# A change to a kernel

A Trainium2 kernel in Tile for eight cores. Each change is traced through the code before it is run; then its result is given, and at the end why.

## The inputs

From the reference program:

~~~python
D_MODEL = 1024
BATCH = 1
SEQ = 1024
DEPTH = 1
D_MIX = D_MODEL
CONV_WIDTH = D_MIX // 2
CONV_K = 3
RWKV_HEAD = 64
RWKV_WIDTH = D_MIX - CONV_WIDTH
RWKV_HEADS = RWKV_WIDTH // RWKV_HEAD
DECAY_LORA = max(32, int(round(1.8 * math.sqrt(RWKV_WIDTH) / 32)) * 32)
AAA_LORA = max(32, int(round(1.8 * math.sqrt(RWKV_WIDTH) / 32)) * 32)
GATE_LORA = max(32, int(round(0.6 * RWKV_WIDTH ** 0.8 / 32)) * 32)
RWKV_COLS = 3 * RWKV_WIDTH + DECAY_LORA + AAA_LORA + GATE_LORA
IN_COLS = 3 * CONV_WIDTH + RWKV_COLS
D_FF = 128 * ((8 * D_MODEL // 3 + 127) // 128)
MACARON_W = 0.5
NORM_EPS = 1e-6
GN_EPS = 64e-5
N_ADA = 9
kernel_name = "hybrid_conv_rwkv7_macaron_adaln"
_first_inputs = setup_float32
~~~

The reference program's inputs, by name, type and shape, before any split over the cores:

~~~text
x: bfloat16 [1, 1024, 1024]
c: bfloat16 [1, 1024]
w_ada: bfloat16 [1, 1024, 9216]
b_ada: bfloat16 [1, 9216]
ffn1_g_pre: bfloat16 [1, 1024]
ffn1_w1: bfloat16 [1, 1024, 2816]
ffn1_w3: bfloat16 [1, 1024, 2816]
ffn1_w2: bfloat16 [1, 2816, 1024]
ffn1_g_post: bfloat16 [1, 1024]
mix_g_pre: bfloat16 [1, 1024]
w_in: bfloat16 [1, 1024, 3232]
conv_w: bfloat16 [1, 3, 512]
mu_shift: bfloat16 [1, 1696]
w0: bfloat16 [1, 512]
w_up: bfloat16 [1, 32, 512]
a0: bfloat16 [1, 512]
a_up: bfloat16 [1, 32, 512]
g_up: bfloat16 [1, 96, 512]
k_k: bfloat16 [1, 512]
k_a: bfloat16 [1, 512]
r_k: bfloat16 [1, 8, 64]
ln_x_w: bfloat16 [1, 512]
ln_x_b: bfloat16 [1, 512]
w_out: bfloat16 [1, 1024, 1024]
mix_g_post: bfloat16 [1, 1024]
ffn2_g_pre: bfloat16 [1, 1024]
ffn2_w1: bfloat16 [1, 1024, 2816]
ffn2_w3: bfloat16 [1, 1024, 2816]
ffn2_w2: bfloat16 [1, 2816, 1024]
ffn2_g_post: bfloat16 [1, 1024]
~~~

## The kernel

This version passes the check below. Parts that the changes do not touch are left out, as marked.

~~~python
import math
import numpy as np
import concourse.bass as bass
from concourse import mybir
bf = mybir.dt.bfloat16
f32 = mybir.dt.float32
i32 = mybir.dt.int32
AF = mybir.ActivationFunctionType
OP = mybir.AluOpType
AX = mybir.AxisListType
RG = [list(range(8))]
KAPPA = math.exp(-0.5)
EPS = 1e-6
GN_EPS = 64e-5
MAGIC = float(0x5F3759DF)
ET = mybir.EngineType
MANUAL = {ET.PE, ET.SP, ET.Pool}
def input_shard_spec():
    M = ("core_a", "core_b", "hbm")
    last2 = (None, M)
    return {
        "c": last2,
# ... lines 23 to 42 left out
    ident = np.eye(128)
    ones = np.ones((128, 128))
# ... lines 45 to 52 left out
class Plan:
    def __init__(self):
        self.free = {"T": 0.0, "V": 0.0, "S": 0.0, "G": 0.0}
        self.ready = {}
        self.step = 0.0
    def note(self, eng, op, args, kw):
# ... lines 59 to 78 left out
        self.free[eng] = t + cost
        done = t + cost + (0.13 if eng == "T" else 0.2)
        self.ready[out.name] = max(done, self.ready.get(out.name, 0.0))
        if eng in "VS":
            self.step = max(self.step, done)
    def exchange(self, dst, src, dur):
        t = max(self.free["G"], self.ready.get(src.name, 0.0)) + 0.4
        self.free["G"] = t + dur
        self.ready[dst.name] = t + dur
        self.step = max(self.step, t + dur)
class Noted:
    def __init__(self, plan, eng, raw, last=None):
        self._p, self._e, self._r, self._l = plan, eng, raw, last
    def __getattr__(self, op):
        f = getattr(self._r, op)
        def call(*args, **kw):
            ins = f(*args, **kw)
            if self._l is not None and op == "matmul":
                self._l["mm"] = ins
            self._p.note(self._e, op, args, kw)
            return ins
        return call
def run_streams(gens, loader, plan, windows, prio):
    live = [[g, 0.0, None, h] for h, g in enumerate(gens)]
    ld = [loader, 0.0, None, False]
    def now():
        return plan.free["T"]
    def advance(s):
        s[2] = None
        plan.step = 0.0
        try:
            step = next(s[0])
        except StopIteration:
            return False
        if callable(step):
            s[2] = step
        elif s is ld:
            s[1] = now() + step[1]
        else:
            s[1] = max(now(), plan.step) if step[1] else now()
        return True
    def free(t):
        for a, b in windows:
            if a <= t < b:
                return free(b)
        return t
    while live:
        while ld is not None and (ld[2] is None or ld[2]()) and free(max(ld[1], now())) <= now():
            if not advance(ld):
                ld = None
        able = [s for s in live if s[2] is None or s[2]()]
        due = [s for s in able if s[1] <= now()]
        if not due:
            times = [s[1] for s in able]
            if ld is not None and (ld[2] is None or ld[2]()):
                times.append(free(max(ld[1], now())))
            assert times, "streams wait for each other"
            plan.free["T"] = max(now(), min(times))
            continue
        due.sort(key=lambda s: prio[s[3]])
        if not advance(due[0]):
            live.remove(due[0])
def kernel(tc, ins, outs):
    import ml_dtypes
    nc = tc.nc
    out = outs[0]
    plan = Plan()
    last = {"mm": None}
    V, S, G, T = (Noted(plan, e, r, last) for e, r in zip("VSGT", (nc.vector, nc.scalar, nc.gpsimd, nc.tensor)))
    I = {k: v for k, v in ins.items()}
    cnp = _consts().astype(ml_dtypes.bfloat16)
    cdram = nc.inline_tensor(cnp, name="kconsts")
    smask_np = np.ones((128, 256), np.float32)
    smask_np[:, ::64] = 0.0
    mdram = nc.inline_tensor(smask_np, name="kscanmask")
    pid = nc.partition_id()
    with (
        tc.sbuf_pool(name="pc", bufs=1) as pc,
        tc.sbuf_pool(name="pw", bufs=1) as pw,
        tc.sbuf_pool(name="p1", bufs=1) as p1,
        tc.sbuf_pool(name="p2", bufs=2) as p2,
        tc.psum_pool(name="pup", bufs=2) as pup,
        tc.psum_pool(name="py", bufs=1) as py,
        tc.psum_pool(name="pch", bufs=1) as pch,
        tc.psum_pool(name="pmx", bufs=4) as pmx,
        tc.manual_schedule(engines=MANUAL),
    ):
        def gate(load, behind):
            tc.add_manual_dep(
                load.ins, behind.ins.name,
                mybir.DependencyInfo(mybir.DependencyClass.Sync, mybir.DependencyReason.DATA), reason="load order")
        cst = pc.tile([128, cnp.shape[1]], bf, name="cst")
        vrow = pc.tile([120, 128], bf, name="vrow")
        crow = pc.tile([128, 1], bf, name="crow")
        nc.sync.dma_start(out=crow[:], in_=I["c"].rearrange("a p -> p a"))
        nc.scalar.dma_start(out=cst[:], in_=cdram[:, :])
        wada0 = pw.tile([128, 2048], bf, name="wada0", tag="w2_2")
        nc.sync.dma_start(out=wada0[:], in_=I["w_ada"][0][:, 0:2048])
        vlist = (("b_ada", 72), ("ffn1_g_pre", 8), ("ffn1_g_post", 8), ("mix_g_pre", 8),
                 ("mix_g_post", 8), ("ffn2_g_pre", 8), ("ffn2_g_post", 8))
# ... lines 179 to 183 left out
        for o_, i_ in vdma[0:2]:
            nc.sync.dma_start(out=o_, in_=i_)
        xo = []
        for h in range(2):
            xh = p1.tile([64, 1024], bf, name=f"xo{h}", tag=("raw", "rawk")[h])
            nc.sync.dma_start(out=xh[:], in_=I["x"][0][bass.ds(pid * 64 + 512 * h, 64), :])
            xo.append(xh)
        done = set()
        lock = {"y": None, "up": None}
        def now():
            return plan.free["T"]
        windows = []
        def quiet(a, b):
            windows.append((now() + a, now() + b))
        Wq = []
        def bulk(o, i):
            d = nc.sync.dma_start(out=o, in_=i)
            if now() > 1.0:
                gate(d, last["mm"])
        def load_up(pre):
            w1 = pw.tile([128, 8, 352], bf, name="w1", tag="w1")
            w3 = pw.tile([128, 8, 352], bf, name="w3", tag="w3")
            W[pre] = (w1, w3)
            for w, nm in ((w1, "_w1"), (w3, "_w3")):
                v = I[pre + nm][0].rearrange("(k p) c -> p k c", p=128)
                bulk(w[:, 0:4, :], v[:, 0:4, :])
                yield 0.0, 1.15
                bulk(w[:, 4:8, :], v[:, 4:8, :])
                yield 0.0, 1.15
        def load_down(pre, m):
            src = I[pre + "_w2"][0].rearrange("(r q) c -> q r c", q=352)
            mt = 128 if m < 2 else 96
            t = pw.tile([128, 8, 1024], bf, name=f"w2_{m}", tag=f"w2_{m}")
            W.setdefault(pre + "_w2", []).append(t)
            for hh in range(4):
                bulk(t[:mt, 2 * hh:2 * hh + 2, :], src[128 * m:128 * m + mt, 2 * hh:2 * hh + 2, :])
                yield 0.0, 1.6 if m < 2 else 1.2
            done.add((pre, m))
        W = {}
        for _ in load_up("ffn1"):
            pass
        w_in = pc.tile([128, 8, 6, 64], bf, name="w_in")
        w_lo = pc.tile([128, 8, 160], bf, name="w_lo")
        PRr = pc.tile([16, 128], bf, name="PRr")
        G.memset(PRr[:], 0.0)
        PF = pc.tile([128, 32], f32, name="PF")
        wup = pc.tile([64, 64], bf, name="wup")
        gup = pc.tile([96, 64], bf, name="gup")
        smask = pc.tile([128, 256], f32, name="smask")
        def loader():
            yield from load_down("ffn1", 0)
            yield from load_down("ffn1", 1)
            wada1 = pw.tile([128, 7168], bf, name="wada1", tag="x_sb")
            W["ada"] = wada1
            for i in range(2):
                bulk(wada1[:, 1536 * i:1536 * i + 1536], I["w_ada"][0][:, 2048 + 1536 * i:3584 + 1536 * i])
                yield 0.0, 1.3
            done.add("wada")
            yield from load_down("ffn1", 2)
            done.add("w2_1")
            wiv = I["w_in"][0].rearrange("(k p) c -> p k c", p=128)
            bulk(w_lo[:], wiv[:, :, 3072:3232])
            done.add("wlo")
            yield 0.0, 1.8
            for j in (4, 0, 3, 2, 5, 1):
                bulk(w_in[:, :, j, :], wiv[:, :, bass.ds(pid * 64 + 512 * j, 64)])
                yield 0.0, 0.75
            for i in range(2):
                bulk(wada1[:, 3072 + 2048 * i:5120 + 2048 * i], I["w_ada"][0][:, 5120 + 2048 * i:7168 + 2048 * i])
                yield 0.0, 1.6
            done.add("wada2")
            yield lambda: "ada1" in done
            w_out = pw.tile([128, 8, 1024], bf, name="w_out", tag="x_sb")
            W["w_out"] = w_out
            wov = I["w_out"][0].rearrange("(t r p) c -> t p r c", t=2, p=64)
            sel = pid // 4
            for q in range(2):
                idx = sel if q == 0 else 1 - sel
                for i in range(2):
                    bulk(w_out[64 * q:64 * q + 64, 4 * i:4 * i + 4, :], wov[bass.ds(idx, 1), :, 4 * i:4 * i + 4, :].squeeze(0))
                    yield 0.0, 1.6
            yield lambda: ("ffn1_up", 0) in done and ("ffn1_up", 1) in done
            yield from load_up("ffn2")
            yield lambda: ("ffn1_down", 0) in done and ("ffn1_down", 1) in done
            for m in range(3):
                yield from load_down("ffn2", m)
        ld = loader()
        for _ in range(2):
            next(ld)
        ident, ones, onesblk, m_n16t, m_n16, m_c32, m_c64t = (cst[:, 128 * i:128 * i + 128] for i in range(7))
        m_kkr = cst[:, 896:1152]
        m_r = cst[:, 1024:1152]
        cblk = cst[:, 1152:1280]
        zeros = pc.tile([128, 512], bf, name="zeros")
        G.memset(zeros[:], 0.0)
        dmu = pc.tile([128, 2, 2, 128], bf, name="dmu")
        dcv = pc.tile([128, 3, 128], bf, name="dcv")
        rkblk = pc.tile([128, 128], bf, name="rkblk")
        R3 = 64.0 / 9.0
        def rsqrt(x, shape, key):
            y = p2.tile(shape, f32, name="rs_y" + key)
            a = p2.tile(shape, f32, name="rs_a" + key)
            V.tensor_scalar(y[:].bitcast(i32), x.bitcast(i32), -0.5, MAGIC, OP.mult, OP.add)
            V.tensor_tensor(a[:], y[:], y[:], OP.mult)
            V.tensor_tensor(a[:], a[:], x, OP.mult)
            V.scalar_tensor_tensor(a[:], a[:], -10.0 / 3.0, a[:], OP.add, OP.mult)
            V.scalar_tensor_tensor(y[:], a[:], 5.0, y[:], OP.add, OP.mult)
            return y
        def ones_sum(sq, mul, n=64):
            ss = pmx.tile([128, n], f32, name="ss", tag="mx")
            for k in range(8):
                T.matmul(ss[:], ones, sq[:, k, :], start=k == 0, stop=k == 7)
            v = p2.tile([128, n], f32, name="ssv" + str(n))
            V.tensor_scalar(v[:], ss[:], R3 * mul / 1024.0, R3 * EPS, OP.mult, OP.add)
            return rsqrt(v[:], [128, n], "m" + str(n))
        def bc(ap):
            return ap.unsqueeze(2).to_broadcast([128, 8, 64])
        def bt_(r):
            return r.unsqueeze(1).to_broadcast([128, 8, 64])
        def post(yp, hprev, g, mul, name):
            sq = p2.tile([128, 8, 64], bf, name="sq")
            S.activation(sq[:], yp[:], AF.Square)
            t1 = p2.tile([128, 8, 64], f32, name="t1")
            V.tensor_tensor(t1[:], yp[:], bc(g), OP.mult)
            yield 0.0, 0.7
            r = ones_sum(sq, mul)
            V.tensor_tensor(t1[:], t1[:], bt_(r[:]), OP.mult)
            hn = p2.tile([128, 8, 64], f32, name=name)
            V.tensor_tensor(hn[:], t1[:], hprev[:], OP.add)
            yield 0.3, 3.8
            return hn
        def pre(hn, s, sh):
            quiet(2.5, 6.0)
            sq = p2.tile([128, 8, 64], bf, name="sq")
            S.activation(sq[:], hn[:], AF.Square)
            hs = p2.tile([128, 8, 64], f32, name="t1")
            V.tensor_tensor(hs[:], hn[:], bc(s), OP.mult)
            yield 0.0, 0.7
            r = ones_sum(sq, 1.0)
            u = p2.tile([128, 8, 64], bf, name="u_own")
            V.tensor_tensor(hs[:], hs[:], bt_(r[:]), OP.mult)
            V.tensor_tensor(u[:], hs[:], bc(sh), OP.add)
            yield 0.3, 3.8
            return u
        def gather_u(u):
            uT = p2.tile([128, 8, 512], bf, name="uT")
            dst = uT[:].rearrange("p k (r f) -> p k r f", r=8)
            with tc.collective(replica_groups=RG, shared_outs=[uT[:]], sems=1) as cc:
                (rv,) = cc.sems
                inc = cc.remote_dma_broadcast_einops(dst, u[:], remote_sem=rv, repeat="R p k f -> S p k R f")
                cc.wait_inc(rv, inc, acquire=[uT[:]])
            plan.exchange(uT[:], u[:], 4.4)
            return uT
        th = pc.tile([128, 1], f32, name="c_th")
        cond = pc.tile([128, 1], bf, name="cond")
# ... lines 339 to 341 left out
        vec = pc.tile([128, 120], f32, name="vec")
        ada = pc.tile([128, 72], f32, name="ada")
        def ada_send(w, b0, b1, key):
            n = b1 - b0
            pa = pmx.tile([128, n], f32, name="pa" + key, tag="mx")
            for b in range(b0, b1):
                T.matmul(pa[:, b - b0:b - b0 + 1], w[:, 128 * (b - b0):128 * (b - b0) + 128], cond[:], start=True, stop=True)
            mine = pc.tile([128, n], f32, name="adam" + key)
            V.tensor_copy(mine[:], pa[:])
            every = p1.tile([128, 8, n], f32, name="adae" + key, tag="adae" if key == "0" else "lt")
            with tc.collective(replica_groups=RG, shared_outs=[every[:]], sems=1) as cc:
                (rv,) = cc.sems
                inc = cc.remote_dma_broadcast_einops(every[:], mine[:], remote_sem=rv, repeat="R p f -> S p R f")
                cc.wait_inc(rv, inc, acquire=[every[:]])
            plan.exchange(every[:], mine[:], 1.4)
            return every
        def ada_recv(every, b0, b1):
            V.tensor_reduce(ada[:, b0:b1], every[:].rearrange("p r f -> p f r"), AX.X, OP.add)
            V.tensor_tensor(ada[:, b0:b1], ada[:, b0:b1], vec[:, b0:b1], OP.add)
        ev0 = ada_send(wada0, 0, 16, "0")
        pv = pmx.tile([128, 80], bf, name="pv", tag="mx")
        T.transpose(pv[:], vrow[0:80, :], ident[0:80, 0:80])
        V.tensor_copy(vec[:, 0:80], pv[:, 0:80])
        h0 = []
        sq0 = p1.tile([128, 8, 2, 64], bf, name="sq0", tag="lt")
        for h in range(2):
            po = pmx.tile([128, 8, 64], bf, name="po", tag="mx")
            for k in range(8):
                T.transpose(po[:, k, :], xo[h][:, 128 * k:128 * k + 128], ident[0:64, 0:64])
            hT = pc.tile([128, 8, 64], bf, name=f"h0_{h}")
            sqa = S.activation(sq0[:, :, h, :], po[:], AF.Square)
            V.tensor_copy(hT[:], po[:])
            h0.append(hT)
        def adma(out, in_):
            gate(nc.scalar.dma_start(out=out, in_=in_), sqa)
        def two(ap):
            return ap.unsqueeze(1).to_broadcast([ap.shape[0], 2, 64])
        def row(a, b):
            return PRr[a:b, :].rearrange("p (t c) -> p t c", t=2)
# ... lines 381 to 395 left out
        S1 = pc.tile([128, 8], f32, name="S1")
        V.scalar_tensor_tensor(S1[:], ada[:, 8:16], 1.0, vec[:, 72:80], OP.add, OP.mult)
        u1 = []
        for h in range(2):
            u = p2.tile([128, 8, 64], bf, name="u_own")
            hs = p2.tile([128, 8, 64], f32, name="t1")
            V.tensor_tensor(hs[:], h0[h][:], bt_(r0_[:, 64 * h:64 * h + 64]), OP.mult)
            V.tensor_tensor(hs[:], hs[:], bc(S1[:]), OP.mult)
            V.tensor_tensor(u[:], hs[:], bc(ada[:, 0:8]), OP.add)
            u1.append(gather_u(u))
        gv = pc.tile([128, 64], f32, name="gv")
        G1, S2, H2, G2, S3, H3, G3 = (gv[:, 8 * i:8 * i + 8] for i in range(7))
        def pf(i):
            return PF[:, i:i + 1]
        def params():
            pp = pmx.tile([128, 16], bf, name="pp", tag="mx")
            T.transpose(pp[:], PRr[:], ident[0:16, 0:16])
            V.tensor_copy(PF[:, 0:16], pp[:])
            V.tensor_scalar(PF[:, 16:18], PF[:, 0:2], 0.5, None, OP.mult)
# ... lines 415 to 418 left out
            for s in range(2):
                V.tensor_scalar(dmu[:, s, 0, :], ident, pf(13 + s), None, OP.mult)
                V.tensor_scalar(dmu[:, s, 1, :], ident, pf(13 + s), -1.0, OP.mult, OP.mult)
            for i in range(3):
                V.tensor_scalar(dcv[:, i, :], ident, pf(7 + i), None, OP.mult)
            V.tensor_scalar(rkblk[:], onesblk, pf(6), None, OP.mult)
            pgb = pmx.tile([128, 1], f32, name="pgb", tag="mx")
            for o in (0, 64):
                T.matmul(pgb[o:o + 64, :], gup[:], ones[0:96, 0:1], start=True, stop=True)
            V.tensor_copy(PF[:, 25:26], pgb[:])
        def vec_rest():
            pv = pmx.tile([128, 120], bf, name="pv", tag="mx")
            T.transpose(pv[:], vrow[:], ident[0:120, 0:120])
            V.tensor_copy(vec[:, 80:120], pv[:, 80:120])
        def mod_vectors(ev):
            ada_recv(ev, 16, 40)
            V.scalar_tensor_tensor(G1, ada[:, 16:24], 0.25, vec[:, 80:88], OP.mult, OP.mult)
            V.scalar_tensor_tensor(S2, ada[:, 32:40], 1.0, vec[:, 88:96], OP.add, OP.mult)
            V.tensor_copy(H2, ada[:, 24:32])
        def mod_vectors2(ev):
            ada_recv(ev, 40, 72)
            V.tensor_tensor(G2, ada[:, 40:48], vec[:, 96:104], OP.mult)
            V.scalar_tensor_tensor(S3, ada[:, 56:64], 1.0, vec[:, 104:112], OP.add, OP.mult)
            V.tensor_copy(H3, ada[:, 48:56])
            V.scalar_tensor_tensor(G3, ada[:, 64:72], 0.25, vec[:, 112:120], OP.mult, OP.mult)
        def bank_zero(ps, n):
            T.matmul(ps, zeros[:, 0:128], zeros[:, 0:n], start=True, stop=False, skip_group_check=True)
        def new_hid():
            hid = p2.tile([128, 3, 512], bf, name="hid")
            G.memset(hid[96:128, 2, :], 0.0)
            hidR = p2.tile([128, 3, 8, 64], bf, name="hidR")
            return hid, hidR
        def a2a_hid(hid, hidR, m0, m1):
            with tc.collective(replica_groups=RG, shared_outs=[hidR[:, m0:m1]], sems=1) as cc:
                (rv,) = cc.sems
                inc = cc.remote_dma_broadcast_einops(
                    hidR[:, m0:m1], hid[:, m0:m1, :].rearrange("p m (s f) -> p m s f", s=8), remote_sem=rv,
                    rearrange="R p m S f -> S p m R f")
                cc.wait_inc(rv, inc, acquire=[hidR[:, m0:m1]])
            plan.exchange(hidR[:], hid[:], 2.8)
        def up(key, uT, hid, hidR, sends, on_first=None):
            w1, w3 = W[key]
            for m in range(3):
                mt = 128 if m < 2 else 96
                ps = []
                for w in (w1, w3):
                    p = pup.tile([128, 512], f32, name="pu", tag="up")
                    for k in range(8):
                        mm = T.matmul(p[:mt, :], w[:, k, 128 * m:128 * m + mt], uT[:, k, :], start=k == 0, stop=k == 7)
                        if on_first is not None:
                            on_first(mm)
                            on_first = None
                        if k % 2 == 1:
                            yield 0.55, 0.0
                    ps.append(p)
                    if w is w1 and m == 2:
                        quiet(1.5, 4.5)
                    if w is w1:
                        tg = p2.tile([128, 512], f32, name="tg", tag="t1")
                        S.activation(tg[:mt], p[:mt], AF.Tanh, scale=0.5)
                        V.scalar_tensor_tensor(tg[:mt], tg[:mt], 1.0, p[:mt], OP.add, OP.mult)
                V.tensor_tensor(hid[:mt, m, :], tg[:mt], ps[1][:mt], OP.mult)
                for m0, m1 in sends:
                    if m1 == m + 1:
                        a2a_hid(hid, hidR, m0, m1)
        def down(key, hidR, yp, ms, zero):
            yield lambda: (key, 0) in done
            w2 = W[key + "_w2"]
            if zero:
                bank_zero(yp[:].rearrange("p k f -> p (k f)"), 512)
            for m in ms:
                mt = 128 if m < 2 else 96
                yield lambda: (key, m) in done
                for r in range(8):
                    for k in range(8):
                        T.matmul(yp[:, k, :], w2[m][:mt, r, 128 * k:128 * k + 128], hidR[:mt, m, r, :], start=False,
                                 stop=m == 2 and r == 7, skip_group_check=True)
                    yield 0.28, 0.0
        lo_own = []
        for h in range(2):
            t = pc.tile([128, 2, 64], bf, name=f"lo_own{h}")
            G.memset(t[:], 0.0)
            lo_own.append(t)
        def lora_own(u, h):
            pl = pmx.tile([128, 2, 64], f32, name="pl", tag="mx")
# ... lines 504 to 509 left out
            lg = p2.tile([128, 2, 513], bf, name="lg", tag="hidR")
            dst = lg[:, :, 1:513].rearrange("p s (r f) -> p s r f", r=8)
            with tc.collective(replica_groups=RG, shared_outs=[lg[:, :, 1:513]], sems=1) as cc:
                (rv,) = cc.sems
                inc = cc.remote_dma_broadcast_einops(dst, lo_own[h][:], remote_sem=rv, repeat="R p s f -> S p s R f")
                cc.wait_inc(rv, inc, acquire=[lg[:, :, 1:513]])
            plan.exchange(lg[:], lo_own[h][:], 2.0)
            return lg
        state = {"S": None, "praw": None, "pr": None, "lt": None}
        def n4(ap):
            return ap.rearrange("p (n c) -> p n c", n=4)
        def je(ap):
            return ap.rearrange("p (j e) c -> p j e c", e=2)
        def m4(m, n=4):
            return m.unsqueeze(1).to_broadcast([128, n, 128])
        def mixer(uT, lg, h):
            st = state
            def seq(name):
                return lambda: h == 0 or (name, 0) in done
# ... lines 529 to 531 left out
            RK = pmx.tile([128, 2, 256], f32, name="RK", tag="mx")
            VP = pmx.tile([128, 2, 256], f32, name="VP", tag="mx")
            CC = pmx.tile([128, 2, 256], f32, name="CC", tag="mx")
            def proj(jr, dr, jc, dc):
                for q in range(2):
                    pr_, pc_ = (64, 0) if q == 0 else (0, 64)
                    for k in range(8):
                        rhs = uT[:, k, 256 * q:256 * q + 256]
                        T.matmul(dr[pr_:pr_ + 64], w_in[:, k, jr, :], rhs, start=k == 0, stop=k == 7)
                        T.matmul(dc[pc_:pc_ + 64], w_in[:, k, jc, :], rhs, start=k == 0, stop=k == 7)
                        if k % 2 == 1:
                            yield 0.25, 0.0
            tmx = p1.tile([128, 3, 257], f32, name="tmx")
            mix = p1.tile([128, 3, 256], bf, name="mix")
            carry = p2.tile([128, 3, 1], f32, name="carry")
            def shifted(i, src):
                S.activation(tmx[:, i, 1:257], src, AF.Copy, scale=pf(10 + i))
                if h == 0:
                    G.memset(tmx[64:128, i, 0:1], 0.0)
                else:
                    V.tensor_copy(tmx[64:128, i, 0:1], st["praw"][64:128, i, :])
                V.tensor_copy(tmx[0:64, i, 0:1], tmx[64:128, i, 256:257])
                V.scalar_tensor_tensor(mix[:, i, :], src, pf(20 + i), tmx[:, i, 0:256], OP.mult, OP.add)
                V.tensor_copy(carry[64:128, i, :], tmx[0:64, i, 256:257])
# ... lines 556 to 558 left out
            kraw = p1.tile([128, 256], bf, name="kraw")
            V.tensor_scalar(kraw[:], k_, pf(2), None, OP.mult)
            sqk = p1.tile([128, 256], bf, name="sqk")
# ... lines 562 to 566 left out
            ltc = p2.tile([128, 2, 1], bf, name="ltc")
            V.tensor_copy(ltc[:], lg[:, :, 512:513])
            st["lt"] = ltc
            lm = p1.tile([128, 2, 512], bf, name="lm")
            for s in range(2):
                pl = pup.tile([128, 512], f32, name="lmp", tag="up")
# ... lines 573 to 582 left out
            zw = pup.tile([128, 256], f32, name="zw", tag="up")
# ... lines 584 to 586 left out
            thw = p1.tile([128, 256], f32, name="thw")
            S.activation(thw[:], zw[:], AF.Tanh, bias=pf(16), scale=0.5)
            V.tensor_scalar(thw[:], thw[:], 1.0, None, OP.add)
            cum = p1.tile([128, 256], f32, name="cum")
            V.tensor_tensor_scan(cum[:], smask[:], thw[:], 0.0, OP.mult, OP.add)
            yield 0.2, 0.0
            pss = pmx.tile([128, 2, 2], f32, name="pss", tag="mx")
            for j in range(2):
                T.matmul(pss[:, j, :], sqk[:, 128 * j:128 * j + 128], onesblk.rearrange("p (q c) -> p q c", q=2)[:, :, 0], start=True, stop=True)
            inv4 = p1.tile([128, 2, 2], f32, name="inv4")
            V.tensor_scalar(inv4[:], pss[:], 1e-24, None, OP.max)
            V.reciprocal(inv4[:], inv4[:])
            invb = p1.tile([128, 2, 2, 64], bf, name="invb")
            V.tensor_copy(invb[:], inv4[:].unsqueeze(3).to_broadcast([128, 2, 2, 64]))
            yield 0.2, 0.0
            za = pup.tile([128, 256], f32, name="za", tag="up")
# ... lines 603 to 605 left out
            tha = p1.tile([128, 256], bf, name="tha")
            S.activation(tha[:], za[:], AF.Tanh, bias=pf(17), scale=0.5)
            ep = p1.tile([128, 4, 65], bf, name="ep")
            G.memset(ep[:, :, 0:1], 1.0)
            S.activation(ep[:, :, 1:65], n4(cum[:]), AF.Exp, scale=-0.5 * KAPPA)
            en = p1.tile([128, 256], bf, name="en")
            S.activation(en[:], cum[:], AF.Exp, scale=0.5 * KAPPA)
            aa = p1.tile([128, 256], bf, name="aa")
            S.activation(aa[:], tha[:], AF.Copy, bias=0.5, scale=0.5)
            fa = p1.tile([128, 256], bf, name="fa")
            S.activation(fa[:], tha[:], AF.Identity, bias=pf(19), scale=pf(18))
            Dx = p2.tile([128, 4], f32, name="Dx")
            S.activation(Dx[:], n4(cum[:])[:, :, 63:64].rearrange("p n c -> p (n c)"), AF.Exp, scale=-0.5 * KAPPA)
            zg = pup.tile([128, 256], f32, name="zg", tag="up")
# ... lines 620 to 622 left out
            g_ = p2.tile([128, 256], bf, name="g_")
# ... lines 624 to 628 left out
            cpre = p1.tile([128, 256], bf, name="cpre")
            S.activation(cpre[:], VP[:, 1, :], AF.Copy)
            V.tensor_tensor(aa[:], aa[:], kraw[:], OP.mult)
            pinv = pmx.tile([128, 2, 128], f32, name="pinv", tag="mx")
# ... lines 633 to 636 left out
            bt = p2.tile([128, 256], bf, name="bt")
            V.tensor_tensor(bt[:], aa[:], en[:], OP.mult)
            k2 = p1.tile([128, 256], bf, name="k2")
            V.tensor_tensor(k2[:], k_, fa[:], OP.mult)
            kt = p2.tile([128, 256], bf, name="kt")
            V.tensor_tensor(kt[:], k2[:], en[:], OP.mult)
            ar = p2.tile([128, 2, 2, 128], bf, name="ar")
            def arv(x):
                return ar[:, :, x, :].rearrange("p j (e c) -> p j e c", e=2)
# ... lines 646 to 649 left out
            dsw = p2.tile([128, 1], f32, name="dsw")
# ... lines 651 to 653 left out
            rkb = p1.tile([128, 256], bf, name="rkb")
            V.tensor_tensor(rkb[:], r_, k2[:], OP.mult)
            yield 0.0, 2.0
            XT = p1.tile([128, 4, 128], bf, name="XT0", tag="vXT0")
            X = p1.tile([128, 4, 128], bf, name="X0", tag="vX0")
            rawr = p1.tile([128, 4, 256], bf, name="rawr")
            rawk = p1.tile([128, 4, 256], bf, name="rawk")
            rawa = p1.tile([128, 4, 128], bf, name="rawa")
            for qq in range(2):
                o = slice(64 * qq, 64 * qq + 64)
                P1 = pmx.tile([128, 2, 256], f32, name="P1", tag="mx")
                A1 = pmx.tile([128, 2, 128], f32, name="A1", tag="mx")
                K1 = pmx.tile([128, 2, 256], f32, name="K1", tag="mx")
# ... lines 667 to 671 left out
                for j in range(2):
                    js = slice(128 * j, 128 * j + 128)
                    rhs = ar[o, j, :, :].rearrange("p x c -> p (x c)")
                    T.matmul(K1[:, j, :], kt[o, js], rhs, start=True, stop=True)
                b2 = slice(2 * qq, 2 * qq + 2)
                V.tensor_tensor(XT[:, b2, :], P1[:, :, 0:128], m4(m_n16t, 2), OP.mult)
                V.tensor_tensor(X[:, b2, :], A1[:], m4(m_n16, 2), OP.mult)
                S.activation(rawa[:, b2, :], A1[:], AF.Copy)
                S.activation(rawr[:, b2, :], P1[:], AF.Copy)
                S.activation(rawk[:, b2, :], K1[:], AF.Copy)
                yield 0.9, 0.0
            done.add(("prep", h))
            if h == 0:
                yield lambda: "wada2" in done
                ev2 = ada_send(W["ada"][:, 3072:7168], 40, 72, "2")
                done.add("ada1")
                mod_vectors2(ev2)
            def mm4(lhs, rhs, name, eng, add=None, scale=None):
                ps = pmx.tile([128, 4, 128], f32, name="pi", tag="mx")
                for b in range(4):
                    if add is not None:
                        T.matmul(ps[:, b, :], ident, add[:, b, :], start=True, stop=False)
                    T.matmul(ps[:, b, :], lhs[:, b, :], rhs[:, b, :], start=add is None, stop=True)
                o = p1.tile([128, 4, 128], bf, name=name, tag="v" + name.rstrip("0123456789") + str(int(name[-1]) % 2))
                if eng is S:
                    S.activation(o[:], ps[:], AF.Copy, scale=1.0 if scale is None else scale)
                elif scale is None:
                    V.tensor_copy(o[:], ps[:])
                else:
                    V.tensor_scalar(o[:], ps[:], scale, None, OP.mult)
                return o
            X2 = mm4(XT, X, "X1", V)
            X2T = mm4(X, XT, "XT1", S)
            MT = p1.tile([128, 4, 128], bf, name="MT0", tag="vMT0")
            V.tensor_tensor(MT[:], XT[:], m4(ident), OP.add)
            RBt = p2.tile([128, 4, 128], bf, name="RBt")
            G.tensor_tensor(RBt[:], rawr[:, :, 128:256], m4(m_r), OP.mult)
            KR = p2.tile([128, 4, 256], bf, name="KR")
            G.tensor_tensor(KR[:], rawk[:], m_kkr.unsqueeze(1).to_broadcast([128, 4, 256]), OP.mult)
            pT = pmx.tile([128, 3, 2, 128], bf, name="pT", tag="mx")
            pV = pmx.tile([128, 2, 128], f32, name="pV", tag="mx")
            for j in range(2):
                js = slice(128 * j, 128 * j + 128)
                for x, src in enumerate((ar[:, j, 0, :], bt[:, js], kt[:, js])):
                    T.transpose(pT[:, x, j, :], src, ident)
                T.matmul(pV[:, j, :], v_[:, js], cblk, start=True, stop=True)
            RHS = p2.tile([128, 2, 2, 128], bf, name="RHS")
            Tm = p2.tile([128, 3, 2, 128], bf, name="Tm")
            S.activation(Tm[:, 2], pV[:], AF.Copy)
            S.activation(RHS[:, :, :, 0:64].rearrange("p q j c -> p j q c"), pT[:, 0].rearrange("p j (q c) -> p j q c", q=2), AF.Copy)
            V.tensor_copy(Tm[:, 0:2], pT[:, 1:3])
            def tm(x, qq, j, rows=slice(0, 128)):
                return Tm[rows, x, j, 64 * qq:64 * qq + 64]
            yield 1.5, 0.5
            X4 = mm4(X2T, X2, "X2", V)
            X4T = mm4(X2, X2T, "XT2", S)
            MT = mm4(X2, MT, "MT1", V, add=MT)
            C32 = p1.tile([128, 4, 128], bf, name="C32")
            V.tensor_tensor(C32[:], rawa[:], m4(m_c32), OP.mult)
            yield 1.4, 0.2
            ymix = p2.tile([128, 512], bf, name="ymix")
            pr = p2.tile([128, 258], bf, name="pr")
            V.tensor_tensor(pr[:, 2:258], CC[:, 0, :], cpre[:], OP.mult)
            if h == 0:
                G.memset(pr[0:64, 0:2], 0.0)
            else:
                V.tensor_copy(pr[0:64, 0:2], st["pr"][64:128, 256:258])
            V.tensor_copy(pr[64:128, 0:2], pr[0:64, 256:258])
            st["pr"] = pr
            cpo = p1.tile([128, 256], bf, name="cpo")
            S.activation(cpo[:], CC[:, 1, :], AF.Copy)
            done.add(("conv", h))
            X8 = mm4(X4T, X4, "X3", S)
            MT = mm4(X4, MT, "MT2", V, add=MT)
            C64T = p1.tile([128, 4, 128], bf, name="C64T")
            V.tensor_tensor(C64T[:], rawr[:, :, 0:128], m4(m_c64t), OP.mult)
            pcv = pmx.tile([128, 256], f32, name="pcv", tag="mx")
# ... lines 749 to 753 left out
            MT = mm4(X8, MT, "MT3", V, add=MT)
            pk = pmx.tile([128, 4, 64], f32, name="pk", tag="mx")
            for qq in range(2):
                for j in range(2):
                    b = 2 * qq + j
                    T.matmul(pk[:, b, :], KR[:, b, 0:128], tm(2, qq, j), start=True, stop=True)
            S.activation(RHS[:].rearrange("p q j c -> p (q j) c")[:, :, 64:128], pk[:], AF.Copy)
            yield 0.8, 1.1
            pM = pmx.tile([128, 4, 128], bf, name="pM", tag="mx")
            for b in range(4):
                T.transpose(pM[:, b, :], MT[:, b, :], ident)
            M3 = p1.tile([128, 4, 128], bf, name="M3")
            V.tensor_copy(M3[:], pM[:])
            Wn = mm4(C32, MT, "T1", S, scale=-1.0)
            pbs = pmx.tile([128, 256], f32, name="pbs", tag="mx")
            T.matmul(pbs[:], rkblk[:], rkb[:], start=True, stop=True)
            bon = p2.tile([128, 256], bf, name="bon")
            V.tensor_tensor(bon[:], pbs[:], v_, OP.mult)
            yield 0.7, 1.1
            MT = mm4(M3, Wn, "MT4", V, add=MT)
# ... lines 774 to 779 left out
            nPQ = mm4(MT, R2n, "R2", V, add=R1n)
            done.add(("intra", h))
            yield 0.3, 1.1
            yield seq("mixer")
            GT = p1.tile([128, 2, 2, 64], bf, name="GT")
            H = p1.tile([128, 2, 2, 64], f32, name="H")
            for e in range(2):
                pg = pmx.tile([128, 2, 2, 64], f32, name="pg", tag="mx")
                es = slice(64 * e, 64 * e + 64)
                for qq in range(2):
                    for j in range(2):
                        b = 2 * qq + j
                        o = slice(64 * qq, 64 * qq + 64)
                        T.matmul(pg[o, 0, j, :], nPQ[es, b, 0:64], tm(0, qq, j, es), start=True, stop=False)
                        T.matmul(pg[o, 0, j, :], ident[es, es], ident[es, es], start=False, stop=True)
                        oq = qq if not (e == 1 and j == 1) else 1 - qq
                        oo = slice(64 * oq, 64 * oq + 64)
                        T.matmul(pg[oo, 1, j, :], tm(1, qq, j, es), tm(2, qq, j, es), start=True, stop=False)
                        T.matmul(pg[oo, 1, j, :], tm(0, qq, j, es), nPQ[es, b, 64:128], start=False, stop=True)
                S.activation(GT[:, :, e, :], pg[:, 0], AF.Copy)
                V.tensor_tensor(H[:, :, e, :], pg[:, 1], Dx[:].rearrange("p (j e) -> p j e", e=2)[:, :, e:e + 1].to_broadcast([128, 2, 64]), OP.mult)
            prt = pmx.tile([128, 2, 128], f32, name="prt", tag="mx")
# ... lines 802 to 805 left out
            RT = p1.tile([128, 2, 128], bf, name="RT")
            V.tensor_tensor(RT[:], prt[:], ar[:, :, 1, :], OP.add)
            yield 1.2, 1.0
            ch = pch.tile([128, 8, 64], f32, name="ch", tag="ch")
            bank_zero(ch[:].rearrange("p j c -> p (j c)"), 512)
            if st["S"] is None:
                S0 = pc.tile([128, 64], bf, name="S_init")
# ... lines 813 to 815 left out
            yn = p1.tile([128, 2, 2, 64], bf, name="yn")
            for qq in (1, 0):
                o = slice(64 * qq, 64 * qq + 64)
                pY = ch[:, 6 - 2 * qq:8 - 2 * qq, :]
                for j in range(2):
# ... lines 821 to 823 left out
                for j in range(2):
                    for e in range(2):
                        n = (1 - qq) * 4 + j * 2 + e
                        oq = qq if not (e == 1 and j == 1) else 1 - qq
                        oo = slice(64 * oq, 64 * oq + 64)
                        T.matmul(ch[oo, n % 4, :], GT[o, j, e, :], Sst[o, :], start=False, stop=True, skip_group_check=True)
                        T.matmul(pY[64 * e:64 * e + 64, j, :], RT[o, j, 64 * e:64 * e + 64], Sst[o, :], start=False, stop=True, skip_group_check=True)
                        Sn = p2.tile([128, 64], bf, name=f"Sx{n}")
                        V.scalar_tensor_tensor(Sn[oo, :], ch[oo, n % 4, :], Dx[oo, 2 * j + e:2 * j + e + 1], H[oo, j, e, :], OP.mult, OP.add)
                        Sst = Sn
                        yield 0.1, 0.4
                vv = p1.tile([128, 2], f32, name=f"vv{qq}")
                for j in range(2):
                    gj = p1.tile([128, 64], bf, name="gj")
                    S.activation(gj[:], pY[:, j, :], AF.Square, accum_out=vv[:, j:j + 1])
                V.tensor_scalar(vv[:], vv[:], R3 / 64, R3 * GN_EPS, OP.mult, OP.add)
                rs = rsqrt(vv[:], [128, 2], f"g{qq}")
                V.tensor_tensor(yn[:, :, qq, :], pY, rs[:].unsqueeze(2).to_broadcast([128, 2, 64]), OP.mult)
            st["S"] = Sst
            quiet(1.5, 6.0)
            yield 0.0, 2.5
            pyT = pmx.tile([128, 2, 128], bf, name="pyT", tag="mx")
            for j in range(2):
                T.transpose(pyT[:, j, :], yn[:, j, :, :].rearrange("p q c -> p (q c)"), ident)
            oo_ = p1.tile([128, 256], bf, name="oo_")
            S.activation(oo_[:], pyT[:].rearrange("p j c -> p (j c)"), AF.Identity, scale=pf(4), bias=pf(5))
            V.tensor_tensor(oo_[:], oo_[:], bon[:], OP.add)
            V.tensor_tensor(ymix[64:128, 0:256], oo_[64:128, :], g_[64:128, :], OP.mult)
            V.tensor_tensor(ymix[0:64, 256:512], oo_[0:64, :], g_[0:64, :], OP.mult)
            yR = p2.tile([128, 8, 64], bf, name="yR", tag="hid")
            with tc.collective(replica_groups=RG, shared_outs=[yR[:]], sems=1) as cc:
                (rv,) = cc.sems
                inc = cc.remote_dma_broadcast_einops(yR[:], ymix[:].rearrange("p (s f) -> p s f", s=8), remote_sem=rv, rearrange="R p S f -> S p R f")
                cc.wait_inc(rv, inc, acquire=[yR[:]])
            plan.exchange(yR[:], ymix[:], 2.2)
            done.add(("mixer", h))
            yield 0.2, 4.5
            return yR
        def store(hn, h):
            hb = p2.tile([128, 8, 64], bf, name="u_own")
            V.tensor_copy(hb[:], hn[:])
            yield 0.0, 0.7
            pf_ = pmx.tile([64, 8, 128], bf, name="pf_", tag="mx")
            for k in range(8):
                T.transpose(pf_[:, k, :], hb[:, k, :], ident)
            fo = p1.tile([64, 1024], bf, name="fo", tag="raw" if h == 0 else "rawk")
            S.activation(fo[:], pf_[:].rearrange("p k c -> p (k c)"), AF.Copy)
            fe = pw.tile([64, 8, 1024], bf, name="fe", tag="x_sb" if h == 0 else "w2_0")
            with tc.collective(replica_groups=RG, shared_outs=[fe[:]], sems=1) as cc:
                (rv,) = cc.sems
                inc = cc.remote_dma_broadcast_einops(fe[:], fo[:], remote_sem=rv, repeat="R p f -> S p R f")
                cc.wait_inc(rv, inc, acquire=[fe[:]])
            nc.sync.dma_start(out=out[0, 512 * h:512 * h + 512, :].rearrange("(r p) c -> p r c", p=64), in_=fe[:])
            yield 0.3, 0.0
        def take(what, h):
            yield lambda: lock[what] is None
            lock[what] = h
        def take_y(h):
            yield lambda: lock["y"] is None
            lock["y"] = h
        prio = {0: 5, 1: 6}
        def ffn(h, key, uT, sends, prios, on_first=None):
            prio[h] = prios[0]
            hid, hidR = new_hid()
            yield from take("up", h)
            yield from up(key, uT, hid, hidR, sends, on_first)
            lock["up"] = None
            done.add((key + "_up", h))
            yield 0.0, 5.5 if h == 1 else 3.5
            if key == "ffn1" and h == 0:
                yield lambda: "wada" in done
                ev1 = ada_send(W["ada"][:, 0:3072], 16, 40, "1")
                vec_rest()
                mod_vectors(ev1)
                yield 0.7, 0.0
            prio[h] = prios[1]
            yield from take_y(h)
            yp = py.tile([128, 8, 64], f32, name="yp", tag="y")
            yield from down(key, hidR, yp, (0, 1, 2), True)
            done.add((key + "_down", h))
            return yp
        def stream(h):
            yp = yield from ffn(h, "ffn1", u1[h], ((0, 3),), ((5, 4), (6, -1))[h])
            prio[h] = h
            ph = post(yp, h0[h], G1, 0.25, "h1")
            yield next(ph)
            lock["y"] = None
            h1 = yield from ph
            u = yield from pre(h1, S2, H2)
            uT = gather_u(u)
            if h == 0:
                yield lambda: "wlo" in done
                params()
            lg = lora_own(u, h)
            yield 0.6, 5.0
            yR = yield from mixer(uT, lg, h)
            prio[h] = (3, 1)[h]
            yield from take_y(h)
            yp = py.tile([128, 8, 64], f32, name="yp", tag="y")
            for k in range(8):
                for r in range(8):
                    T.matmul(yp[:, k, :], W["w_out"][:, r, 128 * k:128 * k + 128], yR[:, r, :], start=r == 0, stop=r == 7)
                yield 0.28, 0.0
            ph = post(yp, h1, G2, 1.0, "h2")
            yield next(ph)
            lock["y"] = None
            h2 = yield from ph
            u = yield from pre(h2, S3, H3)
            uT = gather_u(u)
            if h == 1:
                done.add("g3")
            yield 0.0, 5.0
            yp = yield from ffn(h, "ffn2", uT, ((0, 3),), ((8, 7), (4, 4))[h])
            prio[h] = (9, 1)[h]
            ph = post(yp, h2, G3, 0.25, "h1")
            yield next(ph)
            lock["y"] = None
            h3 = yield from ph
            if h == 0:
                yield lambda: "g3" in done
            else:
                yield lambda: ("ffn2_down", 0) in done
            yield from store(h3, h)
        run_streams([stream(0), stream(1)], ld, plan, windows, prio)
~~~

## The check

Each version is built for the chip and then run in the instruction-level simulator with its race detector on. The run must end, and the outputs must be finite and agree with the reference within bounds. A version can fail by a data race, a semaphore race, a deadlock, NaN or inf, wrong values, a read of memory that it has not written, or a refusal by the build. The simulator fills memory that was never written with NaN and refuses most reads of bytes that still belong to an earlier tile. Tile gives a tile its slot at its first write; tiles of one tag take their slots in the order in which the code first writes them, while other ready work may be reordered; a deadlock over slots is found when the kernel is built. The race detector takes semaphore waits and drains, with what follows from them, as order. Queue order serves between TensorE's matmuls and transposes, except in the row-tile case below; on another engine it does not order a compute instruction's write after an earlier compute instruction's read, whatever the distance. It also counts as data races, when nothing orders them, two engines on one PSUM bank and 32-partition quadrant, reads included; two matmuls from different row tiles of one tiling mode into one bank and quadrant; and two Pool instructions in which different Q7 cores both read or both write the same 16 partitions, the cores being counted from each operand's start partition. A wait on an engine's compute instruction covers its earlier compute instructions. Most reads of SBUF or PSUM bytes last written under another tensor's name are refused, padding included.

## Change 1, to the kernel above

~~~diff
--- before.py
+++ after.py
@@ -279,9 +279,15 @@
         dmu = pc.tile([128, 2, 2, 128], bf, name="dmu")
         dcv = pc.tile([128, 3, 128], bf, name="dcv")
         rkblk = pc.tile([128, 128], bf, name="rkblk")
+        identf = pc.tile([128, 128], f32, name="identf")
+        G.tensor_copy(identf[:], ident)
         R3 = 64.0 / 9.0
         def rsqrt(x, shape, key):
             y = p2.tile(shape, f32, name="rs_y" + key)
+            if plan.free["G"] <= plan.ready[x.name]:
+                G.tensor_scalar(y[:], x, 1.0 / R3, -0.5, OP.mult, OP.pow)
+                plan.step = max(plan.step, plan.ready[y[:].name])
+                return y
             a = p2.tile(shape, f32, name="rs_a" + key)
             V.tensor_scalar(y[:].bitcast(i32), x.bitcast(i32), -0.5, MAGIC, OP.mult, OP.add)
             V.tensor_tensor(a[:], y[:], y[:], OP.mult)
@@ -859,6 +865,44 @@
             done.add(("mixer", h))
             yield 0.2, 4.5
             return yR
+        def send_out(fo, h):
+            fe = pw.tile([64, 8, 1024], bf, name="fe", tag="x_sb" if h == 0 else "w2_0")
+            with tc.collective(replica_groups=RG, shared_outs=[fe[:]], sems=1) as cc:
+                (rv,) = cc.sems
+                inc = cc.remote_dma_broadcast_einops(fe[:], fo[:], remote_sem=rv, repeat="R p f -> S p R f")
+                cc.wait_inc(rv, inc, acquire=[fe[:]])
+            plan.exchange(fe[:], fo[:], 4.0)
+            nc.sync.dma_start(out=out[0, 512 * h:512 * h + 512, :].rearrange("(r p) c -> p r c", p=64), in_=fe[:])
+        def token_major(hn):
+            hk = pw.tile([64, 8, 128], f32, name="hk", tag="w1")
+            for i in range(2):
+                ph = pmx.tile([64, 4, 128], f32, name="ph", tag="mx")
+                for k in range(4):
+                    T.transpose(ph[:, k, :], hn[:, 4 * i + k, :], identf[:])
+                S.activation(hk[:, 4 * i:4 * i + 4, :], ph[:], AF.Copy)
+                yield 0.8, 0.0
+            return hk
+        def post_store(yp, hk, g, mul, h):
+            sq = p2.tile([128, 8, 64], bf, name="sq")
+            S.activation(sq[:], yp[:], AF.Square)
+            t1 = p2.tile([128, 8, 64], bf, name="u_own")
+            V.tensor_tensor(t1[:], yp[:], bc(g), OP.mult)
+            yield 0.0, 0.7
+            ss = pmx.tile([64, 1], f32, name="ss", tag="mx")
+            for k in range(8):
+                T.matmul(ss[:], sq[:, k, :], ones[:, 0:1], start=k == 0, stop=k == 7)
+            v = p2.tile([64, 1], f32, name="ssv1")
+            V.tensor_scalar(v[:], ss[:], R3 * mul / 1024.0, R3 * EPS, OP.mult, OP.add)
+            r = rsqrt(v[:], [64, 1], "m1")
+            pf_ = pmx.tile([64, 8, 128], bf, name="pf_", tag="mx")
+            for k in range(8):
+                T.transpose(pf_[:, k, :], t1[:, k, :], ident)
+            fo = p1.tile([64, 1024], bf, name="fo", tag="raw" if h == 0 else "rawk")
+            for i in range(2):
+                f4 = slice(4 * i, 4 * i + 4)
+                V.scalar_tensor_tensor(fo[:, 512 * i:512 * i + 512].rearrange("p (k c) -> p k c", k=4), pf_[:, f4, :], r[:, 0:1], hk[:, f4, :], OP.mult, OP.add)
+            send_out(fo, h)
+            yield 0.3, 0.0
         def store(hn, h):
             hb = p2.tile([128, 8, 64], bf, name="u_own")
             V.tensor_copy(hb[:], hn[:])
@@ -868,12 +912,7 @@
                 T.transpose(pf_[:, k, :], hb[:, k, :], ident)
             fo = p1.tile([64, 1024], bf, name="fo", tag="raw" if h == 0 else "rawk")
             S.activation(fo[:], pf_[:].rearrange("p k c -> p (k c)"), AF.Copy)
-            fe = pw.tile([64, 8, 1024], bf, name="fe", tag="x_sb" if h == 0 else "w2_0")
-            with tc.collective(replica_groups=RG, shared_outs=[fe[:]], sems=1) as cc:
-                (rv,) = cc.sems
-                inc = cc.remote_dma_broadcast_einops(fe[:], fo[:], remote_sem=rv, repeat="R p f -> S p R f")
-                cc.wait_inc(rv, inc, acquire=[fe[:]])
-            nc.sync.dma_start(out=out[0, 512 * h:512 * h + 512, :].rearrange("(r p) c -> p r c", p=64), in_=fe[:])
+            send_out(fo, h)
             yield 0.3, 0.0
         def take(what, h):
             yield lambda: lock[what] is None
@@ -882,14 +921,16 @@
             yield lambda: lock["y"] is None
             lock["y"] = h
         prio = {0: 5, 1: 6}
-        def ffn(h, key, uT, sends, prios, on_first=None):
+        def ffn(h, key, uT, sends, prios, tail=None):
             prio[h] = prios[0]
             hid, hidR = new_hid()
             yield from take("up", h)
-            yield from up(key, uT, hid, hidR, sends, on_first)
+            yield from up(key, uT, hid, hidR, sends)
             lock["up"] = None
             done.add((key + "_up", h))
-            yield 0.0, 5.5 if h == 1 else 3.5
+            yield 0.0, 5.5 if h == 1 and tail is None else 3.5
+            if tail is not None:
+                hk = yield from token_major(tail)
             if key == "ffn1" and h == 0:
                 yield lambda: "wada" in done
                 ev1 = ada_send(W["ada"][:, 0:3072], 16, 40, "1")
@@ -901,7 +942,7 @@
             yp = py.tile([128, 8, 64], f32, name="yp", tag="y")
             yield from down(key, hidR, yp, (0, 1, 2), True)
             done.add((key + "_down", h))
-            return yp
+            return yp if tail is None else (yp, hk)
         def stream(h):
             yp = yield from ffn(h, "ffn1", u1[h], ((0, 3),), ((5, 4), (6, -1))[h])
             prio[h] = h
@@ -933,15 +974,15 @@
             if h == 1:
                 done.add("g3")
             yield 0.0, 5.0
-            yp = yield from ffn(h, "ffn2", uT, ((0, 3),), ((8, 7), (4, 4))[h])
-            prio[h] = (9, 1)[h]
+            yp = yield from ffn(h, "ffn2", uT, ((0, 3),), ((8, 7), (4, 4))[h], h2 if h == 1 else None)
+            prio[h] = 1
+            if h == 1:
+                yp, hk = yp
+                yield from post_store(yp, hk, G3, 0.25, h)
+                return
             ph = post(yp, h2, G3, 0.25, "h1")
             yield next(ph)
             lock["y"] = None
             h3 = yield from ph
-            if h == 0:
-                yield lambda: "g3" in done
-            else:
-                yield lambda: ("ffn2_down", 0) in done
             yield from store(h3, h)
         run_streams([stream(0), stream(1)], ld, plan, windows, prio)
~~~

### Trace

1. Hunks in order.
 - Setup: new `identf` (pool `pc`, [128,128] f32, 512 B per partition), written by Pool.
 - `rsqrt`: a Pool branch taken when `plan.free["G"] <= plan.ready[x.name]`.
 - `send_out`: the old `fe` block plus a `plan.exchange`.
 - `token_major`: `hk` in tag `w1`, two `ph` tiles in `mx`.
 - `post_store`: `t1` in tag `u_own`, `ss` and `pf_` in `mx`, `ssv1`, `rs_ym1`, `fo`.
 - `store`: calls `send_out`.
 - `ffn`: `on_first` dropped, `tail` added.
 - `stream`: h=1 ends in `post_store` without clearing `lock["y"]`; the waits on "g3" and `("ffn2_down", 0)` go; `prio[0]` becomes 1 at the end.

2. `identf`. `ident` is sliced from `cst` before this line, and `cst` is loaded whole by DMA. `G.tensor_copy(identf[:], ident)` is SBUF to SBUF, bf16 to f32, legal on Pool. It stands before the first collective in Pool's order and waits only on that DMA. All 128 columns are written under this name before the transposes read them.

3. Does the Pool `rsqrt` compute the same value? Old path: y0 ≈ x^-0.5, a = x·y0² ≈ 1, (1 − 10/3)·1 = −7/3, plus 5 gives 8/3. With x = (64/9)·m, x^-0.5 = (3/8)·m^-0.5, so the result is m^-0.5. New path: `(x / R3) ** -0.5` = m^-0.5. They agree. m carries a positive epsilon and sums of squares, so no NaN arises from a negative base.

4. Operands of that branch: the printed callers pass `v[:]` and `vv[:]`, SBUF f32 tiles written by `V.tensor_scalar`, so Pool touches no PSUM there. The call that makes `r0_` is left out. The Trainium skill does not say that Pool lacks a power operation, so a refusal cannot be derived. `plan.ready[x.name]` needs a key; `note` sets `self.ready[out.name] = ...`, and `exchange` already takes `.name` of an AP, so the printed lines support both lookups.

5. Pool hazards. The new instruction reads x and writes y, both starting at partition 0. For these two operands each core works on its own 16 partitions, as the Trainium skill's GPSIMD page states. V's later read of y, and V's rewrite of the `ssv` slot two tiles on, cross engines and get waits from Tile. Pool order follows code order, and the source of x is issued earlier, so no backward edge appears among the manual engines.

6. `token_major` shapes. `hn[:, 4i+k, :]` is [128,64] f32; with `identf` the output is [64,128] f32. `ph` is 4·128·4 = 2048 B, exactly one bank. Trips i=0 cover k 0..3, i=1 cover 4..7, and ACT fills `hk[:, 0:4]` then `hk[:, 4:8]`. Transposes do not accumulate between columns, so repeated clearing of the bank's bits costs nothing. `hk` needs 8·128·4 = 4096 B against w1's 8·352·2 = 5632 B. It fits.

7. Can `hk` take w1's slot while stream 0 still needs ffn2's w1? The danger is h=1 taking `lock["up"]` first. `mixer` h=1 waits at `yield seq("mixer")` for h=0's mixer, then still runs eight chain steps, group norm, and an exchange. From mixer's end both streams have the same w_out, post, pre and gather. So h=0 asks for "up" a chain's length (roughly 10 µs) earlier, and the lock holds through all 48 matmuls of its up. h=1's up follows it, then `hk`. The first `S.activation` therefore waits only on earlier PE instructions.

8. `lock["y"]` is never cleared by h=1 after its ffn2 down. Could h=0 want it afterwards? h=0 finishes its up first, and h=1's up cannot start until then. h=0 at priority 8 may starve behind h=1's up at priority 4, because each `yield 0.55, 0.0` leaves h=1 due at once. After the up, however, h=1 yields `0.0, 3.5`, which sets its time to `plan.step`; `a2a_hid` pushed that past now by at least 0.4 + 2.8. In this gap h=0 is due and its `take_y` sets the lock. h=1 then runs `token_major` and stops at its own `take_y` until h=0's `post` releases it. The assertion "streams wait for each other" is not reached on this order.

9. Removed waits. "g3" kept `fe` of h=0 out of `x_sb` until h=1 was past w_out. If h=0's down comes after h=1's up, h=1's w_out is already issued. If h=0 were to run down earlier, h=1's w_out at priority 1 would go through once y is released, during h=0's multi-microsecond vector wait and ahead of its store. Either way w_out's reads precede `fe`. The `("ffn2_down", 0)` wait guarded `w2_0`; h=1 now gets y only after h=0's down, so those reads precede h=1's `fe`.

10. `post_store`. `ss` [64,1]: stationary `sq[:, k, :]` [128,64], moving `ones[:, 0:1]` [128,1], start at k=0, stop at 7. `v` and `r` are [64,1] f32, and the Pool or V path accepts that. `t1` is [128,8,64] bf16, the `u_own` shape. `pf_` [64,8,128] bf16 is 2048 B. The fused op has one PSUM input (`pf_`), an SBUF scalar and SBUF `hk`, so the skill's limit of one PSUM tensor input per VectorE instruction holds. Two trips write `fo` columns 0..511 and 512..1023, the whole tile.

11. Arithmetic: (yp·G3)ᵀ·r + h2ᵀ per token, with r on the token partition; this equals the former h3 transposed. bf16 rounding of `t1` is comparable to the earlier rounding of `hb`.

12. Slots and sends. `mx` has four slots; `ph`, `ss` and `pf_` each have readers that depend only on earlier work. `send_out` keeps the collective, its own semaphore and the output DMA after `acquire=[fe[:]]`; the added `plan.exchange` changes only modelled time. `fo` keeps its tags. SBUF growth is 512 B plus a few tiny tiles; the total cannot be formed.

13. Weighing: no certain fault emerges. The riskiest new access is `hk` in w1's slot, closed by `yield from take("up", h)` together with h=0's lead; next is the uncleared y lock, closed by the exchange gap after h=1's up. Residual risk lies in the modelled timing and in Pool's power op. The forecast is a pass.

Verdict before the run: it passes the check (chance of passing: 77 in 100).

### Result

The version was refused by the build.

~~~text
AssertionError: tensor_scalar on nc.gpsimd: op0=mult and op1=pow must each be one of bypass, add, subtract, mult, max, min, is_equal, is_gt, is_ge, is_le, is_lt, the Pool engine's TENSOR_SCALAR op set (neuron-cc: NCC_IXCG966 "Instruction engine check failed (Pool)"; a bit-vector op pair is a Vector-engine-only form there, NCC_IBIR766). not_equal and the bit-vector ops run on nc.vector.tensor_scalar; divide, pow, mod and abs_max on neither engine's tensor_scalar
~~~

## Trying a fix

The message refuses a `tensor_scalar` on `nc.gpsimd` whose op0 is mult and op1 is pow. The only such call is `G.tensor_scalar(y[:], x, 1.0 / R3, -0.5, OP.mult, OP.pow)`, which the change put into `rsqrt`. Mult is in the Pool set that the message lists; pow is not. The branch is reached when `plan.free["G"] <= plan.ready[x.name]`, and building its instruction is enough for the refusal. Moving it to `V` would not help: the message bars pow from both engines. A repair must supply m^-0.5 from permitted operations. The five `V` lines below already do so. Spelling them out on Pool would lose the single instruction that the branch was for, so the branch goes. The other printed `G` calls are memset, tensor_copy and tensor_tensor with mult.

~~~diff
--- before.py
+++ after.py
@@ -285,8 +285,4 @@
         def rsqrt(x, shape, key):
             y = p2.tile(shape, f32, name="rs_y" + key)
-            if plan.free["G"] <= plan.ready[x.name]:
-                G.tensor_scalar(y[:], x, 1.0 / R3, -0.5, OP.mult, OP.pow)
-                plan.step = max(plan.step, plan.ready[y[:].name])
-                return y
             a = p2.tile(shape, f32, name="rs_a" + key)
             V.tensor_scalar(y[:].bitcast(i32), x.bitcast(i32), -0.5, MAGIC, OP.mult, OP.add)
~~~

No pow is left, and every `rsqrt` call takes the five Vector instructions of the version that passed, for [64, 1] too. The token-major tail, `identf` and `send_out` stay. Beside the tiles of the version that passed and those of change 1, the patch adds at most the small `rs_am1` pair, and it moves the modelled order back towards the old one. The remaining risks are unrun parts of the change: the fp32 transposes, `hk` in the slot of `w1`, the removed waits, and the SBUF total. All look sound on the printed lines. Chance of passing: 77 in 100.

The patched version passed the check.

The run confirms that without the `pow` instruction the build goes through and the rest of the change passes the check; the patched version was not run on a chip. The patch cures the fault and gives up one part of the change, the single-instruction Pool path in `rsqrt`. No hunk that stayed was tested alone.

## Why change 1 failed

The deciding rule comes from the build's message: both ops of a Pool `tensor_scalar` have to lie in that engine's set, whatever the operands, and the refusal falls while the kernel is being built. The message does not say which call of `rsqrt` took the branch. Before the change no call of `rsqrt` fell under this rule, because `rsqrt` used VectorE alone, with mult and add pairs.

On a chip. The build refuses this version, so no program exists and nothing reaches a chip.

The trace in hindsight. Step 4 went wrong. It reached the exact place and concluded that "a refusal cannot be derived", which closes the point on the absence of a rule. The code gave a strong hint: the kernel computes its inverse square root by `V.tensor_scalar(y[:].bitcast(i32), x.bitcast(i32), -0.5, MAGIC, OP.mult, OP.add)` and four further operations, although one pow would replace them, and no other printed line uses `OP.pow`. The op list itself is printed only in the message, so the hint supports suspicion rather than proof.

Step 3 checked the arithmetic of an instruction that the build would not allow. Step 10 is wrong where it says that the Pool path accepts the [64, 1] tiles: that path is the refused instruction, at any shape. Step 13 named the Pool op as residual risk but ranked `hk` in w1's slot as the riskiest access. The patched version keeps that slot use and the uncleared y lock, and passed.

To carry over. When a change moves a `tensor_scalar` to Pool or gives it a new op pair, check both ops against Pool's TENSOR_SCALAR set: pow, divide, mod and abs_max are refused there and on VectorE's `tensor_scalar` as well.
